# A change to a kernel

A Trainium2 kernel in Tile. Each change is traced through the code before it is run; then its result is given, and at the end why.

## The inputs

From the reference program:

~~~python
D_MODEL = 1024
BATCH = 1
SEQ = 1024
DEPTH = 1
DEC_BATCH = 8
DEC_SEQ = 16
PAST_LEN = 512
CHUNK = 64
LEFT_CHUNKS = 8
BAND = LEFT_CHUNKS * CHUNK
N_HEADS = 16
HEAD_DIM = 64
ATTN_WIDTH = N_HEADS * HEAD_DIM
ATTN_SCALE = HEAD_DIM ** -0.5
MAX_REL = 128
LRU_WIDTH = 1024
LRU_BLOCKS = 16
LRU_BLOCK = LRU_WIDTH // LRU_BLOCKS
CONV_W = 4
LRU_C = 8.0
PEER_HEADS = 8
N_KEYS = 128
N_EXPERTS = N_KEYS * N_KEYS
D_KEY = 256
HALF_KEY = D_KEY // 2
TOPK_HALF = 16
TOPK = 16
TOKEN_BLOCK = 128
EPS = 1e-6
NEG_INF = -1e30
IN_COLS = 3 * ATTN_WIDTH + 2 * LRU_WIDTH + 2 * D_MODEL
SPLITS = (ATTN_WIDTH, 2 * ATTN_WIDTH, 3 * ATTN_WIDTH, 3 * ATTN_WIDTH + LRU_WIDTH,
          3 * ATTN_WIDTH + 2 * LRU_WIDTH, 3 * ATTN_WIDTH + 2 * LRU_WIDTH + D_MODEL)
kernel_name = 'hybrid_stream_band_rglru_peer'
~~~

The reference program's inputs, by name, type and shape:

~~~text
x_prompt: float32 [1, 1024, 1024]
x_sample: float32 [8, 16, 1024]
cache_k: float32 [1, 8, 512, 16, 64]
cache_v: float32 [1, 8, 512, 16, 64]
state_conv: float32 [1, 8, 3, 1024]
state_lru: float32 [1, 8, 1024]
norm_mix: float32 [1, 1024]
w_in: float32 [1, 1024, 7168]
rel_table: float32 [1, 16, 257]
conv_w: float32 [1, 4, 1024]
conv_b: float32 [1, 1024]
lru_wr: float32 [1, 16, 64, 64]
lru_br: float32 [1, 1024]
lru_wi: float32 [1, 16, 64, 64]
lru_bi: float32 [1, 1024]
lru_lambda: float32 [1, 1024]
w_branch_attn: float32 [1, 1024, 1024]
w_branch_lru: float32 [1, 1024, 1024]
w_out: float32 [1, 1024, 1024]
norm_ffn: float32 [1, 1024]
peer_wq: float32 [1, 1024, 2048]
peer_keys1: float32 [1, 8, 128, 128]
peer_keys2: float32 [1, 8, 128, 128]
peer_u: float32 [1, 16384, 1024]
peer_v: float32 [1, 16384, 1024]
norm_final: float32 [1024]
~~~

## The kernel

This version passes the check below.

~~~python
from collections import deque
from contextlib import ExitStack
import numpy as np
import concourse.bass as bass
import concourse.tile as tile
from concourse import mybir
from concourse._compat import with_exitstack
F32 = mybir.dt.float32
U32 = mybir.dt.uint32
I32 = mybir.dt.int32
U16 = mybir.dt.uint16
F32R = mybir.dt.float32r
F16 = mybir.dt.float16
BF16 = mybir.dt.bfloat16
ACTF = mybir.ActivationFunctionType
ALU = mybir.AluOpType
AX = mybir.AxisListType
D = 1024
KT = 8
NPB = 8
SB = 8
NB = 9
TT = NB * 128
NH = 16
EPS = 1e-6
NEG = -1e30
LOW = -3e38
GELU_A = 0.044715
GELU_C = 0.7978845608028654
CQ, CK, CV, CX, CG, CGA, CGR = (8 * i for i in range(7))
GROUPS = ((0, 1), (2, 3, 4, SB), (5, 6, 7))
DENSE = (3, 4, SB, 7)
GATHER = (0, 1, 2, 5, 6)
ROW_BUFS = 6
RAW_BUFS = 4
S_BUFS = (10, 8, 8)
RATE = (0, 0.4, 1.9)
LO_DVE = (1, 3, 3, 3)
ECH = 4
def r32(ap):
    return ap.bitcast(F32R)
@with_exitstack
def kernel_body(ctx, tc, a):
    nc = tc.nc
    V, S, P, T = nc.vector, nc.scalar, nc.gpsimd, nc.tensor
    const = ctx.enter_context(tc.tile_pool(name="const", bufs=1))
    w_p = ctx.enter_context(tc.tile_pool(name="w", bufs=2))
    g_p = ctx.enter_context(tc.tile_pool(name="g", bufs=ROW_BUFS))
    res_p = ctx.enter_context(tc.tile_pool(name="res", bufs=1))
    sel_p = ctx.enter_context(tc.tile_pool(name="sel", bufs=1))
    tk = ctx.enter_context(tc.tile_pool(name="tk", bufs=1))
    sm_p = ctx.enter_context(tc.tile_pool(name="sm", bufs=4))
    dr_p = ctx.enter_context(tc.tile_pool(name="dr", bufs=1, space=bass.MemoryType.DRAM))
    ps_p = ctx.enter_context(tc.tile_pool(name="ps_p", bufs=2, space=bass.MemoryType.PSUM))
    ps_s = ctx.enter_context(tc.tile_pool(name="ps_s", bufs=3, space=bass.MemoryType.PSUM))
    ident = const.tile([128, 128], F32, name="ident")
    nc.sync.dma_start(ident, a["ident"])
    par = const.tile([128, 9, 8], F32, name="par")
    nc.sync.dma_start(par, a["par"])
    (CW0, CW1, CW2, CW3, C_B, B_R, B_I, LAM, GAIN) = range(9)
    far = const.tile([128, 16], F32, name="far")
    nc.sync.dma_start(far, a["far_p"])
    far_s = const.tile([128, 2], F32, name="far_s")
    nc.sync.dma_start(far_s, a["far_s"])
    iota = const.tile([128, 128], F16, name="iota")
    P.iota(iota, pattern=[[1, 128]], base=0, channel_multiplier=0, allow_small_or_imprecise_dtypes=True)
    xr_last = const.tile([128, 8, 3], F32, name="xr_last")
    h_last = const.tile([128, 8], F32, name="h_last")
    V.memset(xr_last, 0.0)
    V.memset(h_last, 0.0)
    st_conv = const.tile([128, 8, 8, 3], F32, name="st_conv")
    nc.sync.dma_start(st_conv, a["st_conv"])
    st_lru = const.tile([128, 8, 8], F32, name="st_lru")
    nc.sync.dma_start(st_lru, a["st_lru"])
    conv_s = const.tile([128, 8, 8, 3], F32, name="conv_s")
    lru_s = const.tile([128, 8, 8], F32, name="lru_s")
    hb = const.tile([128, 2, 8], F32, name="hb")
    V.tensor_scalar(hb, par[:, B_R:B_I + 1, :], 0.5, None, op0=ALU.mult)
    sp = const.tile([128, 8], F32, name="sp")
    t0 = const.tile([128, 8], F32, name="sp0")
    t1 = const.tile([128, 8], F32, name="sp1")
    t2 = const.tile([128, 8], F32, name="sp2")
    lam = par[:, LAM, :]
    V.tensor_scalar(t0, lam, -1.0, None, op0=ALU.mult)
    V.tensor_tensor(t1, lam, t0, op=ALU.min)
    S.activation(t1, t1, ACTF.Exp)
    V.tensor_scalar(t2, t1, 2.0, None, op0=ALU.add)
    V.reciprocal(t2, t2)
    V.tensor_tensor(t1, t1, t2, op=ALU.mult)
    V.tensor_tensor(t2, t1, t1, op=ALU.mult)
    V.memset(sp, 1.0 / 17.0)
    for n in (15, 13, 11, 9, 7, 5, 3, 1):
        V.tensor_tensor(sp, sp, t2, op=ALU.mult)
        V.tensor_scalar(sp, sp, 1.0 / n, None, op0=ALU.add)
    V.scalar_tensor_tensor(sp, t1, 2.0, sp, op0=ALU.mult, op1=ALU.mult)
    V.scalar_tensor_tensor(sp, t0, 0.0, sp, op0=ALU.max, op1=ALU.add)
    sp4 = const.tile([128, 8], F32, name="sp4")
    V.tensor_scalar(sp4, sp, 4.0, None, op0=ALU.mult)
    sp4n = const.tile([128, 8], F32, name="sp4n")
    V.tensor_scalar(sp4n, sp, -4.0, None, op0=ALU.mult)
    xt_d = {b: dr_p.tile([128, D], F32, name=f"xt_d{b}") for b in range(NB)}
    s_d = {b: dr_p.tile([8, 128, 2, 128], F32, name=f"s_d{b}") for b in range(NB)}
    e_d = {b: dr_p.tile([128, 128], I32, name=f"e_d{b}") for b in GATHER}
    g_d = {b: dr_p.tile([128, 128], F32, name=f"g_d{b}") for b in GATHER}
    tab_d = {b: dr_p.tile([128, 4, 128], F32, name=f"tab_d{b}") for b in DENSE}
    x2_d = {b: dr_p.tile([128, D], F32, name=f"x2_d{b}") for b in range(NB)}
    def rstd_of(ss, q_="", r=None):
        m = sm_p.tile([128, 1], F32, name="rs_m" + q_)
        V.tensor_scalar(m, ss, 1.0 / D, EPS, op0=ALU.mult, op1=ALU.add)
        if r is None:
            r = sm_p.tile([128, 1], F32, name="rs_r" + q_)
        S.activation(r, m, ACTF.Sqrt)
        V.reciprocal(r, r)
        q = sm_p.tile([128, 1], F32, name="rs_q" + q_)
        V.tensor_tensor(q, r, r, op=ALU.mult)
        V.tensor_tensor(q, q, m, op=ALU.mult)
        V.tensor_scalar(q, q, -0.5, 1.5, op0=ALU.mult, op1=ALU.add)
        V.tensor_tensor(r, r, q, op=ALU.mult)
        return r
    def ssq(x, junk, q_=""):
        ss = sm_p.tile([128, 1], F32, name="ss" + q_)
        S.activation(junk, x, ACTF.Square, accum_out=ss)
        return ss
    def split(hi, lo, src, eng):
        S.copy(r32(hi), src)
        eng.tensor_tensor(r32(lo), src, hi, op=ALU.subtract)
    nw = [0]
    phase = [0]
    def load_split(src, hi=None, lo=None, shape=(128, KT, 128)):
        raw = w_p.tile(list(shape), F32, name="raw", tag="raw", bufs=RAW_BUFS)
        nc.sync.dma_start(raw, src)
        if hi is None:
            hi = w_p.tile(list(shape), F32, name="hi", tag="hi")
            lo = w_p.tile(list(shape), F32, name="lo", tag="lo")
        nw[0] += 1
        split(hi, lo, raw, V if nw[0] % LO_DVE[phase[0]] == 0 else P)
        return hi, lo
    def mm3(out, l, r, first, last):
        (lh, ll), (rh, rl) = l, r
        T.matmul(out, r32(lh), r32(rh), start=first, stop=False)
        T.matmul(out, r32(lh), r32(rl), start=False, stop=False)
        T.matmul(out, r32(ll), r32(rh), start=False, stop=last)
    def proj(src, x, Tn):
        hi, lo = load_split(src)
        ps = ps_p.tile([128, Tn], F32, name="pp", tag="pp")
        for k in range(KT):
            mm3(ps, (hi[:, k, :], lo[:, k, :]), (x[:, 0, k, 0:Tn], x[:, 1, k, 0:Tn]), k == 0, k == KT - 1)
        return ps
    def transpose_in(x, dst, c0):
        pt = ps_s.tile([128, 8, 128], F32, name="tr", tag="S")
        for k in range(8):
            T.transpose(pt[:, k, :], x[:, k * 128:(k + 1) * 128], ident)
        split(dst[:, 0, :, c0:c0 + 128], dst[:, 1, :, c0:c0 + 128], pt, V)
    fill = deque()
    def tick(n=1):
        for _ in range(n):
            if fill:
                fill.popleft()()
    def mixer(mp, blocks, t0, rate, after):
        nb = len(blocks)
        Tn = nb * 128
        pb = [b for b in blocks if b < NPB]
        Tp = len(pb) * 128
        samp = SB in blocks
        due = [0.0]
        def scr(shape, name, dt=F32):
            return mp["s"].tile(shape, dt, name=name, tag="s")
        def pair(name):
            return mp["big"].tile([128, 2, KT, Tn], F32, name=name, tag="big")
        def pj(src, x):
            ps = proj(src, x, Tn)
            due[0] += rate
            while due[0] >= 1.0:
                due[0] -= 1.0
                tick()
            return ps
        xn = pair("xn")
        gain = w_p.tile([128, D], F32, name="gain", tag="raw", bufs=RAW_BUFS)
        nc.sync.dma_start(gain, a["norm_mix"].to_broadcast([128, D]))
        for i, b in enumerate(blocks):
            x = w_p.tile([128, D], F32, name="x", tag="hi")
            nc.sync.dma_start(x, a["x"][b])
            xs = w_p.tile([128, D], F32, name="xs", tag="lo")
            r = rstd_of(ssq(x, xs))
            V.scalar_tensor_tensor(xs, x, r, gain, op0=ALU.mult, op1=ALU.mult)
            transpose_in(xs, xn, i * 128)
        ol = pair("ol")
        def lru_in(c):
            ps = pj(a["w_in"][CX + c], xn)
            bd = mp["b"].tile([128, 2, 128], F32, name="bd")
            nc.sync.dma_start(bd, a["lru_bd"][c])
            xr = scr([128, 3 + Tn], "xr")
            xc = scr([128, Tn], "xc")
            V.tensor_copy(xr[:, 0:3], xr_last[:, c, :])
            S.copy(xr[:, 3:3 + Tp], ps[:, 0:Tp])
            if samp:
                xq = sm_p.tile([128, 8, 19], F32, name="xq", bufs=1)
                V.tensor_copy(xq[:, :, 0:3], st_conv[:, c])
                S.copy(xq[:, :, 3:19], ps[:, Tp:Tn].rearrange("p (s t) -> p s t", s=8))
            V.tensor_copy(xr_last[:, c, :], xr[:, Tp:Tp + 3])
            V.tensor_scalar(xc[:, 0:Tp], xr[:, 0:Tp], par[:, CW0, c:c + 1], par[:, C_B, c:c + 1],
                            op0=ALU.mult, op1=ALU.add)
            for i in range(1, 4):
                V.scalar_tensor_tensor(xc[:, 0:Tp], xr[:, i:i + Tp], par[:, CW0 + i, c:c + 1], xc[:, 0:Tp],
                                       op0=ALU.mult, op1=ALU.add)
            if samp:
                V.tensor_copy(conv_s[:, c], xq[:, :, 16:19])
                xcs = xc[:, Tp:Tn].rearrange("p (s t) -> p s t", s=8)
                V.tensor_scalar(xcs, xq[:, :, 0:16], par[:, CW0, c:c + 1], par[:, C_B, c:c + 1],
                                op0=ALU.mult, op1=ALU.add)
                for i in range(1, 4):
                    V.scalar_tensor_tensor(xcs, xq[:, :, i:i + 16], par[:, CW0 + i, c:c + 1], xcs,
                                           op0=ALU.mult, op1=ALU.add)
            return bd, xc
        def lru_gelu(c):
            ps = pj(a["w_in"][CG + c], xn)
            gb = mp["b"].tile([128, Tn], F32, name="gb", tag="qs", bufs=1)
            S.copy(gb, ps)
            q = scr([128, Tn], "gq")
            S.activation(q, gb, ACTF.Square)
            V.tensor_scalar(q, q, GELU_A, 1.0, op0=ALU.mult, op1=ALU.add)
            P.tensor_tensor(q, q, gb, op=ALU.mult)
            S.activation(q, q, ACTF.Tanh, scale=GELU_C)
            V.scalar_tensor_tensor(gb, q, 1.0, gb, op0=ALU.add, op1=ALU.mult)
            return gb
        def lru_gates(c, bd, xc, gb):
            pr = ps_p.tile([128, Tn], F32, name="pp", tag="pp")
            T.matmul(pr, bd[:, 0, :], xc, start=True, stop=True)
            tr = scr([128, Tn], "tr")
            S.activation(tr, pr, ACTF.Tanh, scale=0.5, bias=hb[:, 0, c:c + 1])
            pi = ps_p.tile([128, Tn], F32, name="pp", tag="pp")
            T.matmul(pi, bd[:, 1, :], xc, start=True, stop=True)
            ti = scr([128, Tn], "ti")
            S.activation(ti, pi, ACTF.Tanh, scale=0.5, bias=hb[:, 1, c:c + 1])
            av = scr([128, Tn], "av")
            S.activation(av, tr, ACTF.Exp, scale=sp4n[:, c:c + 1], bias=sp4n[:, c:c + 1])
            S.activation(tr, tr, ACTF.Tanh, scale=sp4[:, c:c + 1], bias=sp4[:, c:c + 1])
            V.scalar_tensor_tensor(xc, ti, 1.0, xc, op0=ALU.add, op1=ALU.mult)
            S.activation(ti, av, ACTF.Square)
            V.scalar_tensor_tensor(tr, ti, 1.0, tr, op0=ALU.add, op1=ALU.mult)
            S.activation(tr, tr, ACTF.Sqrt)
            V.scalar_tensor_tensor(xc, xc, 0.5, tr, op0=ALU.mult, op1=ALU.mult)
            h = ti
            V.tensor_tensor_scan(h[:, 0:Tp], av[:, 0:Tp], xc[:, 0:Tp], h_last[:, c:c + 1],
                                 op0=ALU.mult, op1=ALU.add)
            V.tensor_copy(h_last[:, c:c + 1], h[:, Tp - 1:Tp])
            if samp:
                bs = xc[:, Tp:Tn].rearrange("p (s t) -> p s t", s=8)[:, :, 0:1]
                as_ = av[:, Tp:Tn].rearrange("p (s t) -> p s t", s=8)[:, :, 0:1]
                ah = sm_p.tile([128, 8, 1], F32, name="ah")
                V.tensor_tensor(ah, as_, st_lru[:, c].unsqueeze(2), op=ALU.mult)
                V.tensor_tensor(bs, bs, ah, op=ALU.add)
                V.memset(as_, 0.0)
                V.tensor_tensor_scan(h[:, Tp:Tn], av[:, Tp:Tn], xc[:, Tp:Tn], 0.0,
                                     op0=ALU.mult, op1=ALU.add)
                V.tensor_copy(lru_s[:, c].unsqueeze(2),
                              h[:, Tp:Tn].rearrange("p (s t) -> p s t", s=8)[:, :, 15:16])
            V.scalar_tensor_tensor(h, h, 0.5, gb, op0=ALU.mult, op1=ALU.mult)
            split(ol[:, 0, c, :], ol[:, 1, c, :], h, V)
        st = lru_in(0)
        for c in range(KT):
            nxt = lru_in(c + 1) if c + 1 < KT else None
            lru_gates(c, *st, lru_gelu(c))
            st = nxt
        mr_d = dr_p.tile([KT, 128, Tn], F32, name=f"mr_d{blocks[0]}")
        def gate(col):
            pg = pj(a["w_in"][col], xn)
            tg = scr([128, Tn], "tg")
            S.activation(tg, pg, ACTF.Tanh, scale=0.5)
            return tg
        tgs = deque([gate(CGR), gate(CGR + 1)])
        for c in range(KT):
            tg = tgs.popleft()
            pm = pj(a["w_bl"][c], ol)
            V.scalar_tensor_tensor(tg, tg, 1.0, pm, op0=ALU.add, op1=ALU.mult)
            nc.sync.dma_start(mr_d[c], tg)
            if c + 2 < KT:
                tgs.append(gate(CGR + c + 2))
        oa = pair("oa")
        w0 = max(0, blocks[0] - 4)
        nprev = blocks[0] - w0
        q_d = dr_p.tile([8, 128, 128], F32, name="q_d") if samp else None
        def softmax(s, n, bias, near):
            if n > 512:
                sv, sn = s[:, :, 0:320], s[:, 1, 64:320]
            else:
                sv, sn = s[:, 0, 0:n], s[:, 0, n - near:n]
            V.tensor_tensor(sn, sn, bias, op=ALU.add)
            mx = sm_p.tile([128, 1], F32, name="mx")
            V.tensor_reduce(out=mx, in_=sv, axis=AX.XY if n > 512 else AX.X, op=ALU.max, negate=True)
            p = scr([128, n], "p")
            sm = sm_p.tile([128, 1], F32, name="sum")
            S.activation(p.rearrange("p (a c) -> p a c", a=2) if n > 512 else p, sv, ACTF.Exp, bias=mx,
                         accum_out=sm)
            V.reciprocal(sm, sm)
            S.activation(p, p, ACTF.Copy, scale=sm)
            return p
        def turn(s, p, n):
            pT = scr([128, n // 128, 128], "pT")
            nk = n // 128
            for m in range(2 if nk > 4 else 1):
                n0, n1 = 4 * m, min(4 * m + 4, nk)
                for k in range(n0, n1):
                    T.transpose(s[:, m, (k - n0) * 128:(k - n0 + 1) * 128], p[:, k * 128:(k + 1) * 128], ident)
                S.copy(pT[:, n0:n1, :].rearrange("p k q -> p (k q)"), s[:, m, 0:(n1 - n0) * 128])
            return pT
        def qkv(hp, st):
            c0 = nprev * 128
            def q_():
                pq = pj(a["w_in"][CQ + hp], xn)
                st["q"] = qT = scr([128, Tn], "qT")
                S.activation(qT, pq, ACTF.Copy, scale=0.125)
                if samp:
                    nc.scalar.dma_start(q_d[hp], qT[:, Tp:Tn])
                st["b"] = bias = mp["b"].tile([128, 2, 256], F32, name="bias")
                nc.sync.dma_start(bias, a["bias_p"][2 * hp:2 * hp + 2].rearrange("h p c -> p h c"))
                for e in range(2):
                    V.tensor_scalar(bias[:, e, :], bias[:, e, :], far[:, 2 * hp + e:2 * hp + e + 1], None,
                                    op0=ALU.subtract)
            def store(dst, src, order):
                for i, b in enumerate(blocks):
                    if i == 0 or b != blocks[i - 1] + 1:
                        n = 1
                        while i + n < nb and blocks[i + n] == b + n:
                            n += 1
                        nc.scalar.dma_start(dst(b, n).rearrange(order), src[:, nprev + i:nprev + i + n, :])
            def k_():
                st["k"] = kT = mp["kv"].tile([128, nprev + nb, 128], F32, name="kT")
                if nprev:
                    nc.sync.dma_start(kT[:, 0:nprev, :],
                                      a["k_all"][w0:w0 + nprev, hp].rearrange("b c t -> c b t"))
                pk = pj(a["w_in"][CK + hp], xn)
                S.copy(kT.rearrange("p b t -> p (b t)")[:, c0:c0 + Tn], pk)
                store(lambda b, n: a["k_all"][b:b + n, hp], kT, "b c t -> c b t")
            def v_():
                st["v"] = vv = mp["kv"].tile([128, nprev + nb, 128], F32, name="vv")
                if nprev:
                    nc.sync.dma_start(vv[:, 0:nprev, :],
                                      a["v_all"][w0:w0 + nprev, :, hp, :].rearrange("b t c -> t b c"))
                pv = pj(a["w_in"][CV + hp], xn)
                vT = scr([128, Tn], "vT")
                S.copy(vT, pv)
                pt = ps_p.tile([128, 4, 128], F32, name="tr", tag="pp")
                for i in range(nb):
                    T.transpose(pt[:, i, :], vT[:, i * 128:(i + 1) * 128], ident)
                S.copy(vv[:, nprev:nprev + nb, :], pt[:, 0:nb, :])
                store(lambda b, n: a["v_all"][b:b + n, :, hp, :], vv, "b t c -> t b c")
            return [q_, k_, v_]
        po_of = {}
        def prompt_unit(hp, st, i, b, e):
            kb0 = max(0, b - 4)
            nk = b - kb0 + 1
            n = nk * 128
            ko = (kb0 - w0) * 128
            r0 = 64 * e
            near = min(256, n)
            def first():
                s = ps_s.tile([128, 2, 512], F32, name="S", tag="S")
                nh = 320 if n > 512 else n
                kf = st["k"].rearrange("p b t -> p (b t)")
                for m in range(n // nh):
                    T.matmul(s[:, m, 0:nh], st["q"][r0:r0 + 64, i * 128:(i + 1) * 128],
                             kf[r0:r0 + 64, ko + m * nh:ko + (m + 1) * nh], start=True, stop=True)
                if b >= 4:
                    V.memset(s[64:128, 0, 0:64], NEG)
                return s, softmax(s, n, st["b"][:, e, 256 - near:256], near)
            def second(pT):
                if e == 0:
                    po_of[hp, i] = ps_p.tile([128, 128], F32, name="pp", tag="pp")
                po = po_of[hp, i]
                for k in range(nk):
                    T.matmul(po[r0:r0 + 64, :], st["v"][:, kb0 - w0 + k, r0:r0 + 64], pT[:, k, :],
                             start=(k == 0), stop=(k == nk - 1))
                if e == 1:
                    c1 = slice(i * 128, (i + 1) * 128)
                    split(oa[:, 0, hp, c1], oa[:, 1, hp, c1], po, V)
            return first, lambda s, p: turn(s, p, n), second
        held = {}
        def sample_unit(hg, sq):
            def load():
                if sq == 0:
                    held["k"] = mp["b"].tile([128, 4, 128], F32, name="kns", tag="kns", bufs=1)
                    nc.sync.dma_start(held["k"], a["k_all"][SB, hg * 4:hg * 4 + 4].rearrange("h c t -> c h t"))
                    held["v"] = mp["b"].tile([128, 4, 128], F32, name="vns", tag="vns", bufs=1)
                    nc.sync.dma_start(held["v"], a["v_all"][SB, :, hg * 4:hg * 4 + 4, :])
                    held["q"] = mp["b"].tile([128, 4, 128], F32, name="qs", tag="qs", bufs=1)
                    nc.sync.dma_start(held["q"], q_d[hg * 4:hg * 4 + 4].rearrange("h c t -> c h t"))
                    held["b"] = mp["b"].tile([128, 128], F32, name="bs1", tag="bs1", bufs=1)
                    nc.sync.dma_start(held["b"], a["bias_s1"][hg])
            def first():
                load()
                vns["v"] = held["v"]
                qbd = mp["b"].tile([128, 4, 32], F32, name="qbd")
                P.memset(qbd, 0.0)
                for e in range(2):
                    r0 = slice(64 * e, 64 * e + 64)
                    P.tensor_copy(qbd[r0, :, 16 * e:16 * e + 16], held["q"][r0, :, 16 * sq:16 * sq + 16])
                bs = mp["b"].tile([128, 256], F32, name="bs")
                nc.sync.dma_start(bs[:, 128:256], a["bias_s2"][hg, sq])
                P.tensor_copy(bs[:, 0:128], held["b"])
                V.tensor_scalar(bs, bs, far_s[:, hg:hg + 1], None, op0=ALU.subtract)
                s = ps_s.tile([128, 2, 512], F32, name="S", tag="S")
                for i in range(4):
                    r = slice(32 * i, 32 * i + 32)
                    ck = mp["c"].tile([128, 512], F32, name="ck", tag="c")
                    nc.sync.dma_start(ck, a["cache_k"][sq, hg * 4 + i])
                    for out, kk in ((s[r, 0, 0:320], ck[:, 0:320]), (s[r, 1, 0:192], ck[:, 320:512]),
                                    (s[r, 1, 192:320], held["k"][:, i, :])):
                        T.matmul(out, qbd[:, i, :], kk, start=True, stop=True, tile_position=(0, 32 * i))
                return s, softmax(s, 640, bs, 256)
            vns = {}
            def second(pT):
                po = ps_p.tile([128, 128], F32, name="pp", tag="pp")
                for i in range(4):
                    cv = mp["c"].tile([128, 4, 128], F32, name="cv", tag="c")
                    nc.sync.dma_start(cv, a["cache_v"][sq, hg * 4 + i])
                    for k in range(5):
                        T.matmul(po[32 * i:32 * i + 32, :], pT[:, k, 32 * i:32 * i + 32],
                                 cv[:, k, :] if k < 4 else vns["v"][:, i, :], start=(k == 0), stop=(k == 4),
                                 tile_position=(0, 32 * i))
                ob = scr([128, 128], "ob")
                S.copy(ob, po)
                pt = ps_p.tile([128, 4, 2, 16], F32, name="tr", tag="pp")
                T.transpose(pt.rearrange("p i e q -> p (i e q)"), ob, ident)
                for e in range(2):
                    r0 = slice(64 * e, 64 * e + 64)
                    c1 = slice(Tp + 16 * sq, Tp + 16 * sq + 16)
                    split(oa[r0, 0, hg * 4:hg * 4 + 4, c1], oa[r0, 1, hg * 4:hg * 4 + 4, c1],
                          pt[r0, :, e, :], V)
            return first, lambda s, p: turn(s, p, 640), second
        late = deque()
        def step(unit, between=()):
            old = late.popleft() if len(late) > 1 or unit is None else None
            if old:
                pT = old[0][1](*old[1])
            if unit:
                late.append((unit, unit[0]()))
            for f in between:
                f()
            if old:
                old[0][2](pT)
        tg_d = dr_p.tile([KT, 128, Tn], F32, name=f"tg_d{blocks[0]}")
        def gate_a(c):
            def go():
                nc.sync.dma_start(tg_d[c], gate(CGA + c))
            return go
        st = {}
        for f in qkv(0, st):
            f()
        for hp in range(8):
            units = [prompt_unit(hp, st, i, b, e) for i, b in enumerate(pb) for e in range(2)]
            if samp and hp >= 4:
                units += [sample_unit(0, 2 * (hp - 4)), sample_unit(0, 2 * (hp - 4) + 1)]
            st = {}
            more = deque(qkv(hp + 1, st) if hp < 7 else [gate_a(c) for c in range(2 if samp else KT)])
            n = len(more)
            for i, u in enumerate(units):
                k = (n * (i + 1)) // len(units) - (n * i) // len(units)
                step(u, [more.popleft() for _ in range(k)])
        if samp:
            for sq in range(8):
                step(sample_unit(1, sq), [gate_a(sq)] if sq >= 2 else ())
        while late:
            step(None)
        mg = pair("mg")
        for c in range(KT):
            tg = scr([128, Tn], "tg")
            nc.sync.dma_start(tg, tg_d[c])
            mr = scr([128, Tn], "mr")
            nc.sync.dma_start(mr, mr_d[c])
            pm = pj(a["w_ba"][c], oa)
            V.scalar_tensor_tensor(tg, tg, 1.0, pm, op0=ALU.add, op1=ALU.mult)
            P.tensor_tensor(tg, mr, tg, op=ALU.add)
            split(mg[:, 0, c, :], mg[:, 1, c, :], tg, V)
        xt2 = pair("xt2")
        x2T = []
        for c in range(KT):
            pm = pj(a["w_o"][c], mg)
            x2c = (mp["c"].tile([128, Tn], F32, name="x2c", tag="c") if c < 4 else
                   mp["kv"].tile([128, Tn], F32, name="x2c", tag=("kT", "vv")[c % 2]))
            x2T.append(x2c)
            xT = scr([128, Tn], "xT")
            nc.sync.dma_start(xT, a["xT"][c, :, t0:t0 + Tn])
            V.scalar_tensor_tensor(x2c, pm, 0.5, xT, op0=ALU.mult, op1=ALU.add)
            gc = par[:, GAIN, c:c + 1]
            S.activation(r32(xt2[:, 0, c, :]), x2c, ACTF.Copy, scale=gc)
            V.scalar_tensor_tensor(r32(xt2[:, 1, c, :]), x2c, gc, xt2[:, 0, c, :], op0=ALU.mult, op1=ALU.subtract)
        rs = []
        def tokens(i):
            b = blocks[i]
            pt = ps_s.tile([128, 8, 128], F32, name="tr", tag="S")
            for k in range(8):
                T.transpose(pt[:, k, :], x2T[k][:, i * 128:(i + 1) * 128], ident)
            hs = []
            ss = sm_p.tile([128, 2], F32, name="ss2")
            for m in range(2):
                x2 = scr([128, 512], "x2")
                S.copy(x2, pt[:, 4 * m:4 * m + 4, :].rearrange("p k t -> p (k t)"))
                nc.scalar.dma_start(x2_d[b][:, m * 512:m * 512 + 512], x2)
                sq = scr([128, 512], "sq")
                S.activation(sq, x2, ACTF.Square, accum_out=ss[:, m:m + 1])
                hs.append((x2, sq))
            V.tensor_tensor(ss[:, 0:1], ss[:, 0:1], ss[:, 1:2], op=ALU.add)
            r = mp["b"].tile([128, 1], F32, name=f"r{i}", bufs=1)
            rstd_of(ss[:, 0:1], "", r)
            rs.append(r)
            for m, (x2, xt) in enumerate(hs):
                V.scalar_tensor_tensor(xt, x2, r, gain[:, m * 512:m * 512 + 512], op0=ALU.mult, op1=ALU.mult)
                nc.scalar.dma_start(xt_d[b][:, m * 512:m * 512 + 512], xt)
        def wq(h):
            keys = mp["b"].tile([128, 2, 128], F32, name="keys", tag="bd")
            nc.sync.dma_start(keys, a["keysT"][h])
            qs = []
            for hf in range(2):
                pq = pj(a["wq"][2 * h + hf], xt2)
                q = scr([128, Tn], "pq")
                S.copy(q, pq)
                qs.append(q)
            return keys, qs
        def scores(h, keys, qs):
            for i, b in enumerate(blocks):
                if i % 2 == 0:
                    so = mp["b"].tile([128, 2, 2, 128], F32, name="so", tag=("kns", "vns")[i // 2], bufs=1)
                sc = ps_p.tile([128, 2, 128], F32, name="pp", tag="pp")
                for hf in range(2):
                    T.matmul(sc[:, hf, :], qs[hf][:, i * 128:(i + 1) * 128], keys[:, hf, :], start=True, stop=True)
                S.activation(so[:, i % 2], sc, ACTF.Copy, scale=rs[i])
                nc.scalar.dma_start(s_d[b][h], so[:, i % 2])
        gain = w_p.tile([128, D], F32, name="gain", tag="raw", bufs=RAW_BUFS)
        nc.sync.dma_start(gain, a["norm_ffn"].to_broadcast([128, D]))
        prev = wq(0)
        for i in range(nb):
            tokens(i)
        for h in range(8):
            nxt = wq(h + 1) if h < 7 else None
            scores(h, *prev)
            if h in after:
                after[h]()
            prev = nxt
    def select(b):
        st = {}
        def head(h):
            def go():
                if h == 0:
                    st["v"] = tk.tile([128, 2, 8, 16], F32, name="val")
                    st["i"] = tk.tile([128, 2, 8, 16], U16, name="idx")
                sc = tk.tile([128, 2, 128], F32, name="sc", bufs=2)
                nc.sync.dma_start(sc, s_d[b][h])
                for hf in range(2):
                    v, ix = st["v"][:, hf], st["i"][:, hf]
                    V.max(v[:, h, 0:8], sc[:, hf, :])
                    V.max_index(ix[:, h, 0:8], v[:, h, 0:8], sc[:, hf, :])
                    V.match_replace(sc[:, hf, :], v[:, h, 0:8], sc[:, hf, :], LOW)
                    V.max(v[:, h, 8:16], sc[:, hf, :])
                    V.max_index(ix[:, h, 8:16], v[:, h, 8:16], sc[:, hf, :])
            return go
        def candidates():
            v1, v2 = st["v"][:, 0], st["v"][:, 1]
            st["c"] = cand = tk.tile([128, 8, 64], F32, name="cand")
            for dst, a0, na, nbb in ((0, 0, 1, 16), (16, 1, 3, 8), (40, 4, 4, 4), (56, 8, 8, 1)):
                V.tensor_tensor(
                    cand[:, :, dst:dst + na * nbb].rearrange("p h (a b) -> p h a b", a=na),
                    v1[:, :, a0:a0 + na].unsqueeze(3).to_broadcast([128, 8, na, nbb]),
                    v2[:, :, 0:nbb].unsqueeze(2).to_broadcast([128, 8, na, nbb]), op=ALU.add)
            st["ts"] = tk.tile([128, 8, 16], F32, name="ts")
            st["tp"] = tk.tile([128, 8, 16], U32, name="tp")
        def pick(h0):
            def go():
                ts, tp, cand = st["ts"], st["tp"], st["c"]
                for h in range(h0, h0 + 4):
                    V.max(ts[:, h, 0:8], cand[:, h, :])
                    V.max_index(tp[:, h, 0:8], ts[:, h, 0:8], cand[:, h, :])
                    V.match_replace(cand[:, h, :], ts[:, h, 0:8], cand[:, h, :], LOW)
                    V.max(ts[:, h, 8:16], cand[:, h, :])
                    V.max_index(tp[:, h, 8:16], ts[:, h, 8:16], cand[:, h, :])
            return go
        def ranks():
            tpf = st["tp"].rearrange("p h k -> p (h k)")
            pf = tk.tile([128, 128], F32, name="pf")
            V.tensor_copy(pf, tpf)
            m1 = tk.tile([128, 128], F32, name="m1")
            m2 = tk.tile([128, 128], F32, name="m2")
            m3 = tk.tile([128, 128], F32, name="m3")
            V.tensor_scalar(m1, pf, 16.0, None, op0=ALU.is_ge)
            V.tensor_scalar(m2, pf, 40.0, None, op0=ALU.is_ge)
            V.tensor_scalar(m3, pf, 56.0, None, op0=ALU.is_ge)
            st["ra"] = ra = tk.tile([128, 128], F32, name="ra")
            st["rb"] = rb = tk.tile([128, 128], F32, name="rb", tag="pf")
            sh = tk.tile([128, 128], U32, name="sh")
            tf = tk.tile([128, 128], F32, name="tf")
            def comb(out, c0, c1, c2, c3):
                V.tensor_scalar(tf, m1, float(c1), float(c0), op0=ALU.mult, op1=ALU.add)
                V.scalar_tensor_tensor(tf, m2, float(c2), tf, op0=ALU.mult, op1=ALU.add)
                V.scalar_tensor_tensor(out, m3, float(c3), tf, op0=ALU.mult, op1=ALU.add)
            comb(sh, 15, -8, -4, -3)
            V.tensor_tensor(sh, tpf, sh, op=ALU.bitwise_and)
            V.tensor_copy(rb, sh)
            comb(sh, 4, -1, -1, -2)
            V.tensor_tensor(sh, tpf, sh, op=ALU.logical_shift_right)
            comb(ra, 0, -1, -5, -42)
            V.tensor_tensor(ra, ra, sh, op=ALU.add)
        def lookup(hf):
            def go():
                rk = st["ra"] if hf == 0 else st["rb"]
                xf = tk.tile([128, 8, 16], F32, name=f"xf{hf}", tag=f"m{1 + 2 * hf}")
                V.tensor_copy(xf, st["i"][:, hf])
                st["e", hf] = res = tk.tile([128, 8, 16], F32, name=f"i{hf}", tag=("m2", "tf")[hf])
                for q in range(2):
                    oh = tk.tile([128, 4, 16, 16], BF16, name="oh", tag="cand")
                    V.tensor_tensor(oh.rearrange("p h k r -> p (h k) r"),
                                    rk[:, 64 * q:64 * q + 64].unsqueeze(2).to_broadcast([128, 64, 16]),
                                    iota[:, 0:16].unsqueeze(1).to_broadcast([128, 64, 16]), op=ALU.is_equal)
                    V.tensor_tensor(oh, oh, xf[:, 4 * q:4 * q + 4].unsqueeze(2).to_broadcast([128, 4, 16, 16]),
                                    op=ALU.mult)
                    V.tensor_reduce(out=res[:, 4 * q:4 * q + 4, :], in_=oh, axis=AX.X, op=ALU.add)
            return go
        def weights():
            ts = st["ts"]
            ii = [st["e", hf].rearrange("p h k -> p (h k)") for hf in range(2)]
            g = tk.tile([128, 8, 16], F32, name="gd", tag="pf")
            V.tensor_tensor(g, ts, ts[:, :, 0:1].to_broadcast([128, 8, 16]), op=ALU.subtract)
            S.activation(g, g, ACTF.Exp)
            sm = tk.tile([128, 8], F32, name="gs")
            V.tensor_reduce(out=sm, in_=g, axis=AX.X, op=ALU.add)
            V.reciprocal(sm, sm)
            V.tensor_tensor(g, g, sm.unsqueeze(2).to_broadcast([128, 8, 16]), op=ALU.mult)
            gf = g.rearrange("p h k -> p (h k)")
            if b in DENSE:
                fill.insert(0 if b == DENSE[3] else min(3, len(fill)), lambda: tables(ii, gf))
            else:
                ei = tk.tile([128, 128], I32, name="ei", tag="ra")
                V.scalar_tensor_tensor(ei, ii[0], 128.0, ii[1], op0=ALU.mult, op1=ALU.add)
                nc.sync.dma_start(e_d[b], ei)
                nc.sync.dma_start(g_d[b], gf)
        def tables(ii, gf):
            pt = ps_p.tile([128, 4, 128], F32, name="tr", tag="pp")
            for n, src in enumerate((ii[0], ii[1], gf)):
                T.transpose(pt[:, n, :], src, ident)
            tab = tk.tile([128, 4, 128], F32, name="tab", tag="cand")
            S.copy(tab[:, 0:2, :], pt[:, 0:2, :])
            gh = tk.tile([128, 128], F16, name="gh")
            S.activation(gh, pt[:, 2, :], ACTF.Copy, scale=16384.0)
            V.tensor_copy(tab[:, 2, :], gh)
            V.scalar_tensor_tensor(tab[:, 3, :], pt[:, 2, :], 16384.0, tab[:, 2, :],
                                   op0=ALU.mult, op1=ALU.subtract)
            rc = tk.tile([128, 128], F32, name="rc", tag="m1")
            V.tensor_scalar(rc, tab[:, 2, :], 1e-30, None, op0=ALU.max)
            V.reciprocal(rc, rc)
            V.tensor_tensor(tab[:, 3, :], tab[:, 3, :], rc, op=ALU.mult)
            nc.sync.dma_start(tab_d[b], tab)
        return ([head(h) for h in range(8)] + [candidates, pick(0), pick(4), ranks, lookup(0), lookup(1), weights])
    def finish(b, x2, tmp, q_=""):
        r = rstd_of(ssq(x2, tmp, q_), q_)
        nc.sync.dma_start(tmp, a["norm_final"].to_broadcast([128, D]))
        V.scalar_tensor_tensor(x2, x2, r, tmp, op0=ALU.mult, op1=ALU.mult)
        nc.sync.dma_start(a["y"][b], x2)
    def gather_rows(table, ei, j):
        t = g_p.tile([128, D], F32, name="row", tag="g")
        P.indirect_dma_start(out=t, out_offset=None, in_=table,
                             in_offset=bass.IndirectOffsetOnAxis(ap=ei[:, j:j + 1], axis=0))
        return t
    def gather(b):
        ei = sel_p.tile([128, 128], I32, name="ei")
        nc.sync.dma_start(ei, e_d[b])
        hh = sel_p.tile([128, 128], F32, name="hh")
        xt = res_p.tile([128, D], F32, name="xt")
        nc.sync.dma_start(xt, xt_d[b])
        for j in range(128):
            u = gather_rows(a["peer_u"], ei, j)
            V.scalar_tensor_tensor(u, u, 1.0, xt, op0=ALU.mult, op1=ALU.mult, accum_out=hh[:, j:j + 1])
        g = sel_p.tile([128, 128], F32, name="gw")
        nc.sync.dma_start(g, g_d[b])
        x2 = res_p.tile([128, D], F32, name="x2")
        nc.sync.dma_start(x2, x2_d[b])
        q = sel_p.tile([128, 128], F32, name="q")
        if b in GROUPS[2]:
            S.activation(q, hh, ACTF.Gelu_apprx_tanh)
            V.tensor_tensor(q, q, g, op=ALU.mult)
        else:
            V.tensor_tensor(q, hh, hh, op=ALU.mult)
            V.tensor_scalar(q, q, GELU_A, 1.0, op0=ALU.mult, op1=ALU.add)
            V.tensor_tensor(q, q, hh, op=ALU.mult)
            S.activation(q, q, ACTF.Tanh, scale=GELU_C)
            V.scalar_tensor_tensor(q, q, 1.0, hh, op0=ALU.add, op1=ALU.mult)
            V.scalar_tensor_tensor(q, q, 0.5, g, op0=ALU.mult, op1=ALU.mult)
        for j in range(128):
            v = gather_rows(peer_v, ei, j)
            V.scalar_tensor_tensor(x2, v, q[:, j:j + 1], x2, op0=ALU.mult, op1=ALU.add)
        tmp = g_p.tile([128, D], F32, name="yf", tag="g")
        finish(b, x2, tmp, "g")
    peer_v = a["peer_v"].rearrange("e p d -> (e p) d")
    NCH = 4 * len(DENSE)
    G_d = dr_p.tile([NCH, 128, 128, 32], F32, name="G_d")
    def build_g(gp, b):
        n0 = 4 * DENSE.index(b)
        st = {}
        def part(c, t4):
            def go():
                if c == 0 and t4 == 0:
                    st["t"] = gp["st"].tile([128, 4, 128], F32, name="tab")
                    nc.sync.dma_start(st["t"], tab_d[b])
                if t4 == 0:
                    st["s"] = gp["st"].tile([128, 128, 32], F32, name="st")
                tab, sg = st["t"], st["s"]
                oh = gp["oh"].tile([128, 4, 3, 128], F16, name="oh1")
                for j in range(4):
                    t = c * 32 + t4 * 4 + j
                    P.tensor_scalar(oh[:, j, 0, :], iota, tab[:, 1, t:t + 1], None, op0=ALU.is_equal)
                    V.tensor_scalar(oh[:, j, 1, :], iota, tab[:, 0, t:t + 1], tab[:, 2, t:t + 1],
                                    op0=ALU.is_equal, op1=ALU.mult)
                    S.activation(oh[:, j, 2, :], oh[:, j, 1, :], ACTF.Copy, scale=tab[:, 3, t:t + 1])
                later.append(lambda: products(c, t4, oh, sg))
                if len(later) > 1:
                    later.popleft()()
            return go
        def products(c, t4, oh, sg):
            pg = ps_p.tile([128, 4, 128], F32, name="pg", tag="pp")
            for j in range(4):
                for n in range(2):
                    T.matmul(pg[:, j, :], oh[:, j, 0, :], oh[:, j, 1 + n, :], start=(n == 0), stop=(n == 1))
            S.activation(sg[:, :, t4 * 4:t4 * 4 + 4].rearrange("p i t -> p t i"), pg, ACTF.Copy,
                         scale=2.0 ** -14)
            if t4 == 7:
                nc.sync.dma_start(G_d[n0 + c], sg)
        later = deque()
        return [part(c, t4) for c in range(4) for t4 in range(8)] + [lambda: later.popleft()()]
    def dense(dp):
        nd = len(DENSE)
        Td = nd * 128
        xt2 = dp["x"].tile([128, 2, KT, Td], F32, name="xd")
        accs = []
        for i, b in enumerate(DENSE):
            x = w_p.tile([128, D], F32, name="xt", tag="lo")
            nc.sync.dma_start(x, xt_d[b])
            transpose_in(x, xt2, i * 128)
            acc = dp["x"].tile([128, D], F32, name=f"acc{i}")
            nc.sync.dma_start(acc, x2_d[b])
            accs.append(acc)
        def u_phase(e, gt):
            tick(2)
            ps = ps_p.tile([128, Td], F32, name="pp", tag="pp")
            hi, lo = load_split(a["peer_ut"][e])
            for k in range(KT):
                mm3(ps, (hi[:, k, :], lo[:, k, :]), (xt2[:, 0, k, :], xt2[:, 1, k, :]), k == 0, k == KT - 1)
            wh = dp["w"].tile([128, Td], F32, name="wh")
            wl = dp["w"].tile([128, Td], F32, name="wl")
            w = dp["w"].tile([128, Td], F32, name="wf", bufs=1)
            S.activation(w, ps, ACTF.Gelu_apprx_tanh)
            w3 = w.rearrange("p (c t) -> p c t", t=32)
            V.tensor_tensor(w3, w3, gt[:, :, e % ECH, :], op=ALU.mult)
            split(wh, wl, w, V)
            return wh, wl
        def load_v(e):
            vh = dp["v"].tile([128, D], F32, name="vh")
            vl = dp["v"].tile([128, D], F32, name="vl")
            return load_split(a["peer_v"][e], vh, vl, (128, D))
        def load_g(c):
            gt = dp["g"].tile([128, NCH, ECH, 32], F32, name="gt")
            nc.sync.dma_start(gt, G_d[:, :, c * ECH:(c + 1) * ECH, :].rearrange("n p i t -> p n i t"))
            return gt
        kept = [ps_s.tile([128, 2, 512], F32, name="S", tag="S") for _ in range(2)]
        def v_phase(c, ws, vs):
            for i in (2, 0, 3, 1):
                held = i < len(kept)
                po = kept[i] if held else ps_s.tile([128, 2, 512], F32, name="S", tag="S")
                c1 = slice(i * 128, i * 128 + 128)
                for n, ((wh, wl), (vh, vl)) in enumerate(zip(ws, vs)):
                    for q, (l, r) in enumerate(((wh, vh), (wh, vl), (wl, vh))):
                        for m in range(2):
                            T.matmul(po[:, m, :], r32(l[:, c1]), r32(r[:, m * 512:m * 512 + 512]),
                                     start=(n == 0 and q == 0 and (c == 0 or not held)),
                                     stop=(n == ECH - 1 and q == 2 and (c == nch - 1 or not held)))
                if not held or c == nch - 1:
                    V.tensor_tensor(accs[i], accs[i], po.rearrange("p m c -> p (m c)"), op=ALU.add)
        nch = 128 // ECH
        gt = load_g(0)
        ws, vs = [u_phase(0, gt)], [load_v(0)]
        for c in range(nch):
            for e in range(c * ECH + 1, (c + 1) * ECH):
                ws.append(u_phase(e, gt))
                vs.append(load_v(e))
            nxt = []
            if c + 1 < nch:
                gt = load_g(c + 1)
                nxt = [u_phase((c + 1) * ECH, gt)]
            v_phase(c, ws, vs)
            ws = nxt
            vs = [load_v((c + 1) * ECH)] if nxt else []
        for i, b in enumerate(DENSE):
            out = w_p.tile([128, D], F32, name="yo", tag="hi")
            finish(b, accs[i], out)
    es_g = ExitStack()
    gp = {}
    for n, blocks in enumerate(GROUPS):
        phase[0] = n
        if n == 2:
            gp["st"] = es_g.enter_context(tc.tile_pool(name="st", bufs=1, side="right", reuse_waits="tile"))
            gp["oh"] = es_g.enter_context(tc.tile_pool(name="oh", bufs=2, side="right", reuse_waits="tile"))
            for b in DENSE[0:3]:
                fill.extend(build_g(gp, b))
        with ExitStack() as es:
            mp = {}
            for nm, bufs in (("big", 2), ("s", S_BUFS[n]), ("kv", 2), ("b", 2), ("c", 5 if SB in blocks else 4)):
                mp[nm] = es.enter_context(tc.tile_pool(name=f"{nm}{n}", bufs=bufs, reuse_waits="tile"))
            late = select(DENSE[3]) if n == 2 else []
            mixer(mp, blocks, sum(len(g) for g in GROUPS[:n]) * 128, RATE[n], dict(enumerate(late[:8])))
        if late:
            fill.extendleft(late[:7:-1])
            fill.extend(build_g(gp, DENSE[3]))
        tick(10 ** 6)
        for b in blocks:
            if b != DENSE[3]:
                fill.extend(select(b))
    es_g.close()
    with ExitStack() as es:
        dp = {nm: es.enter_context(tc.tile_pool(name=f"d{nm}", bufs=bufs, reuse_waits="tile"))
              for nm, bufs in (("x", 1), ("w", ECH + 1), ("v", ECH), ("g", 2))}
        phase[0] = 3
        dense(dp)
    for b in GATHER:
        gather(b)
    nc.sync.dma_start(a["conv_p"], xr_last)
    nc.sync.dma_start(a["lru_p"], h_last)
    nc.sync.dma_start(a["conv_s"], conv_s)
    nc.sync.dma_start(a["lru_s"], lru_s)
def layout(inp):
    f = np.float32
    inp = {k: np.asarray(v) for k, v in inp.items()}
    def wt(w):
        n = w.shape[1] // 128
        return np.ascontiguousarray(w.reshape(8, 128, n, 128).transpose(2, 1, 0, 3))
    def pc(v):
        return v.reshape(8, 128).T
    d = {}
    d["x"] = np.concatenate([inp["x_prompt"].reshape(8, 128, D), inp["x_sample"].reshape(1, 128, D)])
    order = [b for g in GROUPS for b in g]
    d["xT"] = np.ascontiguousarray(d["x"][order].reshape(TT, 8, 128).transpose(1, 2, 0))
    d["ident"] = np.eye(128, dtype=f)
    cw = inp["conv_w"][0]
    d["par"] = np.ascontiguousarray(np.stack(
        [pc(cw[i]) for i in range(4)]
        + [pc(inp["conv_b"][0]), pc(inp["lru_br"][0]), pc(inp["lru_bi"][0]), pc(inp["lru_lambda"][0]),
           pc(inp["norm_ffn"].reshape(D))], axis=1))
    d["norm_mix"] = inp["norm_mix"].reshape(1, D)
    tab = inp["rel_table"][0]
    d["far_p"] = np.ascontiguousarray(np.broadcast_to(tab[:, 256], (128, 16)))
    i = np.arange(128)[:, None]
    j = np.arange(256)[None, :]
    bias = tab[:, np.clip(i + 128 - j, -128, 128) + 128]
    bias[:, 0:64, 192:256] = NEG
    d["bias_p"] = np.ascontiguousarray(bias)
    rows = np.arange(128)
    hl, qi = rows // 16, rows % 16
    heads = np.stack([hg * 8 + hl for hg in range(2)])
    d["far_s"] = np.ascontiguousarray(tab[heads, 256].T)
    kpos = 384 + np.arange(128)
    ix = np.clip(512 + qi[:, None] - kpos[None, :], -128, 128) + 128
    d["bias_s1"] = np.ascontiguousarray(tab[heads[:, :, None], ix[None]])
    b2 = np.full((2, 8, 128, 128), NEG, f)
    ix2 = qi[:, None] - np.arange(16)[None, :] + 128
    new = tab[heads[:, :, None], ix2[None]]
    for s in range(8):
        b2[:, s, :, 16 * s:16 * s + 16] = new
    d["bias_s2"] = b2
    d["norm_ffn"] = inp["norm_ffn"].reshape(1, D)
    d["norm_final"] = inp["norm_final"].reshape(1, D)
    sc = inp["state_conv"][0]
    d["st_conv"] = np.ascontiguousarray(sc.reshape(8, 3, 8, 128).transpose(3, 2, 0, 1))
    d["st_lru"] = np.ascontiguousarray(inp["state_lru"][0].reshape(8, 8, 128).transpose(2, 1, 0))
    d["w_in"] = wt(inp["w_in"][0])
    d["w_ba"] = wt(inp["w_branch_attn"][0])
    d["w_bl"] = wt(inp["w_branch_lru"][0])
    d["w_o"] = wt(inp["w_out"][0])
    d["wq"] = wt(inp["peer_wq"][0])
    bd = np.zeros((8, 128, 2, 128), f)
    for n, w in enumerate((inp["lru_wr"][0], inp["lru_wi"][0])):
        for c in range(8):
            for e in range(2):
                bd[c, 64 * e:64 * e + 64, n, 64 * e:64 * e + 64] = w[2 * c + e]
    d["lru_bd"] = bd
    d["keysT"] = np.ascontiguousarray(
        np.stack([inp["peer_keys1"][0], inp["peer_keys2"][0]], axis=1).transpose(0, 3, 1, 2))
    ck = inp["cache_k"][0]
    d["cache_k"] = np.ascontiguousarray(ck.reshape(8, 512, 8, 128).transpose(0, 2, 3, 1))
    d["cache_v"] = np.ascontiguousarray(
        inp["cache_v"][0].reshape(8, 4, 128, 8, 128).transpose(0, 3, 2, 1, 4))
    d["peer_u"] = inp["peer_u"][0]
    d["peer_ut"] = np.ascontiguousarray(inp["peer_u"][0].reshape(128, 128, 8, 128).transpose(0, 3, 2, 1))
    d["peer_v"] = inp["peer_v"][0].reshape(128, 128, D)
    return d
_OUTS = {
    "y": (NB, 128, D), "k_all": (NB, 8, 128, 128), "v_all": (NB, 128, 8, 128),
    "conv_p": (128, 8, 3), "lru_p": (128, 8), "conv_s": (128, 8, 8, 3), "lru_s": (128, 8, 8),
}
def kernel(**inputs):
    import concourse.bacc as bacc
    from concourse.bass_utils import run_bass_kernel_spmd
    arrays = layout(inputs)
    nc = bacc.Bacc("TRN2", target_bir_lowering=False, num_devices=1)
    aps = {k: nc.dram_tensor(k, v.shape, mybir.dt.from_np(v.dtype), kind="ExternalInput").ap()
           for k, v in arrays.items()}
    for k, s in _OUTS.items():
        aps[k] = nc.dram_tensor(k, s, F32, kind="ExternalOutput").ap()
    with tile.TileContext(nc) as tc:
        kernel_body(tc, aps)
    o = run_bass_kernel_spmd(nc, [arrays], core_ids=[0]).results[0]
    y = np.asarray(o["y"])
    k = np.asarray(o["k_all"]).transpose(0, 3, 1, 2).reshape(TT, D)
    v = np.asarray(o["v_all"]).reshape(TT, D)
    c = np.ascontiguousarray
    def rows(m, lo, hi, shape):
        return c(m[lo:hi]).reshape(shape)
    return (
        c(y[:8]).reshape(1, 1024, D), c(y[8]).reshape(8, 16, D),
        rows(k, 512, 1024, (1, 1, 512, 16, 64)), rows(v, 512, 1024, (1, 1, 512, 16, 64)),
        c(np.asarray(o["conv_p"]).transpose(2, 1, 0)).reshape(1, 1, 3, D),
        c(np.asarray(o["lru_p"]).T).reshape(1, 1, D),
        rows(k, 1024, 1152, (1, 8, 16, 16, 64)), rows(v, 1024, 1152, (1, 8, 16, 16, 64)),
        c(np.asarray(o["conv_s"]).transpose(2, 3, 1, 0)).reshape(1, 8, 3, D),
        c(np.asarray(o["lru_s"]).transpose(2, 1, 0)).reshape(1, 8, D),
    )
~~~

## The check

Each version is built for the chip and then run in the instruction-level simulator with its race detector on. The run must end, and the outputs must be finite and agree with the reference within bounds. A version can fail by a data race, a semaphore race, a deadlock, NaN or inf, wrong values, a read of memory that it has not written, or a refusal by the build. The simulator fills memory that was never written with NaN and refuses most reads of bytes that still belong to an earlier tile. Tile gives a tile its slot at its first write; tiles of one tag take their slots in the order in which the code first writes them, while other ready work may be reordered; a deadlock over slots is found when the kernel is built.

## Change 1, to the kernel above

~~~diff
--- before.py
+++ after.py
@@ -28,13 +28,14 @@
 GELU_A = 0.044715
 GELU_C = 0.7978845608028654
 CQ, CK, CV, CX, CG, CGA, CGR = (8 * i for i in range(7))
-GROUPS = ((0, 1), (2, 3, 4, SB), (5, 6, 7))
-DENSE = (3, 4, SB, 7)
+GROUPS = ((0, 1, SB), (2, 3, 4), (5, 6, 7))
+DENSE = (SB, 3, 4, 7)
 GATHER = (0, 1, 2, 5, 6)
 ROW_BUFS = 6
 RAW_BUFS = 4
-S_BUFS = (10, 8, 8)
-RATE = (0, 0.4, 1.9)
+S_BUFS = (9, 8, 8)
+SELECT = ((0, SB, 1), (3, 4, 2), (5, 6))
+RATE = (0, 1.0, 1.4)
 LO_DVE = (1, 3, 3, 3)
 ECH = 4
 def r32(ap):
@@ -791,26 +792,29 @@
             finish(b, accs[i], out)
     es_g = ExitStack()
     gp = {}
+    late = []
     for n, blocks in enumerate(GROUPS):
         phase[0] = n
-        if n == 2:
-            gp["st"] = es_g.enter_context(tc.tile_pool(name="st", bufs=1, side="right", reuse_waits="tile"))
-            gp["oh"] = es_g.enter_context(tc.tile_pool(name="oh", bufs=2, side="right", reuse_waits="tile"))
-            for b in DENSE[0:3]:
-                fill.extend(build_g(gp, b))
+        if n:
+            if not gp:
+                gp["st"] = es_g.enter_context(tc.tile_pool(name="st", bufs=1, side="right", reuse_waits="tile"))
+                gp["oh"] = es_g.enter_context(tc.tile_pool(name="oh", bufs=2, side="right", reuse_waits="tile"))
+            for b in GROUPS[n - 1]:
+                if b in DENSE:
+                    fill.extend(build_g(gp, b))
         with ExitStack() as es:
             mp = {}
             for nm, bufs in (("big", 2), ("s", S_BUFS[n]), ("kv", 2), ("b", 2), ("c", 5 if SB in blocks else 4)):
                 mp[nm] = es.enter_context(tc.tile_pool(name=f"{nm}{n}", bufs=bufs, reuse_waits="tile"))
-            late = select(DENSE[3]) if n == 2 else []
+            if n == 2 and DENSE[3] in blocks:
+                late = select(DENSE[3])
             mixer(mp, blocks, sum(len(g) for g in GROUPS[:n]) * 128, RATE[n], dict(enumerate(late[:8])))
         if late:
             fill.extendleft(late[:7:-1])
             fill.extend(build_g(gp, DENSE[3]))
         tick(10 ** 6)
-        for b in blocks:
-            if b != DENSE[3]:
-                fill.extend(select(b))
+        for b in SELECT[n]:
+            fill.extend(select(b))
     es_g.close()
     with ExitStack() as es:
         dp = {nm: es.enter_context(tc.tile_pool(name=f"d{nm}", bufs=bufs, reuse_waits="tile"))
~~~

### Trace

1. The diff, hunk by hunk.
   - `GROUPS` moves SB from the second group to the first. All groups now have three blocks, so Tn = 384 everywhere.
   - `DENSE` becomes (8, 3, 4, 7). This sets the `G_d` rows and the `accs` order.
   - `S_BUFS` is (9, 8, 8): tag "s" in group 0 has nine slots.
   - `SELECT` gives the order of queued selections. `RATE` is (0, 1.0, 1.4).
   - Driver loop: `late = []` is hoisted. The `st` and `oh` pools open at n = 1. Builds are queued for dense blocks of the previous group. `late` is filled only at n = 2. The closing extend follows `SELECT[n]`.

2. Group 0, (0, 1, 8), indices. pb = [0, 1], Tp = 256, Tn = 384, w0 = 0, nprev = 0. `xq` takes `ps[:, Tp:Tn]`, columns 256 to 383, viewed as 8 × 16. The prompt scan uses 0:256 and `h[:, Tp - 1:Tp]`. `store` finds runs 0–1 and 8, so it writes k_all[0:2] from kT 0:2 and k_all[8] from kT 2:3. The sample output goes to `Tp + 16 * sq`, at most 256 + 112 + 16 = 384. The 384-column fp32 projection is 1536 bytes, inside the 2 KiB bank the Trainium skill allows one matmul. All ranges stay in bounds.

3. Are sample heads loaded before they exist? `sample_unit(0, 0)` comes at hp = 4. By then `qkv(0..4)` has been emitted, and its load reads k_all[SB, 0:4], v_all[SB] heads 0–3 and q_d[0:4]. hg = 1 starts after hp = 7, with heads 4–7 stored. At hp = 7, `range(2 if samp else KT)` gives gates 0 and 1, and sq = 2..7 gives the other six. `tg_d` is therefore full before the merge reads it.

4. Groups 1 and 2. Group 1 is (2, 3, 4): w0 = 0, nprev = 2, kT has five blocks, c0 = 256 and writes end at 640. Block 4 has kb0 = 0, n = 640, ko = 0, reads 0:640. The previous blocks come from k_all[0:2], written in group 0. Group 2 is unchanged: w0 = 1, nprev = 4, seven blocks. t0 is 0, 384, 768. Does `xT` agree? `layout` builds `order` from the same `GROUPS`, so it does.

5. Recurrent state. `xr_last` and `h_last` pass 0,1 → 2,3,4 → 5,6,7 in prompt order. The sample path uses `st_conv` and `st_lru` and writes `conv_s` and `lru_s` once. SB appears in one group only, so the state is not disturbed.

6. Space in group 0, compared with the passing second group (Tn 512, samp). "big" falls from 2 × 32 KiB to 2 × 24 KiB. "s" grows from 8 to 9 slots of 2560 bytes, plus 2560. "kv" falls from 4 × 3072 to 4 × 1536. "b" and "c" do not grow. The sum shrinks, and `gp` is not yet open. Group 1 now holds `st` (18 KiB) and `oh` (6 KiB), like the passing third group, with Tn = 384, S_BUFS 8 and the same "b" and "c", but smaller kv (2560 against 3584 per slot). It is below an accepted total.

7. Slots of tag "s". In lru: two xc, one xr or gq, then tr, ti, av, at most six. In attention: the current and next qT, the remaining p, the new p, a pT, and one of vT, tg or ob, about seven. In `tokens`: two q from `wq(0)` and up to four halves, six. Against 9 and 8 slots, no tile needs a slot whose release lies behind it.

8. bufs=1 tags of the sample path. At step (1, 0), `load` writes new vns while `second` of (0, 6) and (0, 7) still must read the old one. Can that block? The readers need pT and cv, and a slot of tag "pp" for `po`. The new unit's scores need kns, qs and bs1, whose old readers were emitted in `first` of (0, 7). Nothing the old readers need depends on the new vns, and ready work may pass it. No cycle.

9. Fill at n = 1. After group 0: select(0), select(8), select(1), 45 items; then build_g(8), 33. `weights` of 8 inserts `tables` at index min(3, 15) = 3, hence after heads 0–2 of select(1). Do those heads overwrite what `tables` reads? They write val, idx, sc; `ii` sits in m2 and tf, `gf` in pf, which `ranks` of select(1) writes later. The "cand" tile for `tab` precedes `candidates` of select(1). So tab_d[8] is emitted before part(0, 0) of build_g(8) loads it.

10. Fill at n = 2: select(3), select(4), select(2), build(3), build(4): 45 + 66 + 2 tables = 113. tables(3) lands within select(4), tables(4) within select(2), both before their builds. A mixer makes 96 `pj` calls, so group 1's 79 items end inside it.
   Then `after[0]` in group 2, head 0 of select(7), rewrites val and idx (bufs 1). It comes after 80 + 4 calls, about 117 ticks, so all 113 items are gone. The selections stand first in the queue anyway.

11. After group 2, `late[:7:-1]` with extendleft restores candidates..weights in order; build(7) follows; tables(7) is inserted at 0. `tick(10 ** 6)` drains before `es_g.close()`. select(5) and select(6) then run in dense, 30 items against 256 ticks, ahead of `gather`. For n < 2, `late` is empty, so `if late:` is skipped. Every block has one selection: 0, 8, 1, 3, 4, 2, 5, 6 and 7 through `late`.

12. `G_d` rows. n0 is 0 for 8, 4 for 3, 8 for 4, 12 for 7: sixteen rows, all written. `dense` loads xt_d and x2_d in the same DENSE order, columns i*128 match `gt` rows 4i..4i+3, and `finish(b, accs[i], out)` matches. The reorder is consistent.

13. PSUM tag "pp", two slots. In group 1 an open `po` (e = 0 written), a projection `ps` and a ticked `pg` can be three. With six units, `(3 * (i + 1)) // 6` puts q_, k_, v_ at i = 1, 3, 5, with po open. Does `pg` wait for ever? `ps` has a reader (`S.copy(..., pk)` or the like) that needs neither pg nor po; it may be placed ahead, freeing a slot. `tables(8)` is the 34th item, so it falls at call 34, in `k_` of hp 0, with no po open. In group 2 the tables fall at calls 14 and 26, before attention. No cycle appears.

14. `gp` over two groups. The right-side pools outlive the group 1 pools. `later` is per build, and its final lambda pops the last product, so `sg` of block 8 is stored before block 3's. `sg` is passed as an argument, not reread from `st["s"]`, so part(c + 1, 0) replacing the handle does not redirect products(c, 7).

15. Weighing. No fault was found. The riskiest new access is build_g(8) reading `tab_d[8]` during group 1, closed by `fill.insert(... min(3, len(fill)) ...)`, which places `tables` ahead of the queued build. What remains uncertain is slot order in "pp" under the new tick alignment. The forecast is a pass.

Verdict before the run: it passes the check (chance of passing: 87 in 100).

### Result

The version passed the check.

## Why change 1 passed

A near version produced NaN or inf:

~~~text
NonfiniteError: tab_d8_168 has 65536 nan elements, 100%
~~~

From that version to this one:

~~~diff
--- before.py
+++ after.py
@@ -35,4 +35,5 @@
 RAW_BUFS = 4
 S_BUFS = (9, 8, 8)
+SELECT = ((0, SB, 1), (3, 4, 2), (5, 6))
 RATE = (0, 1.0, 1.4)
 LO_DVE = (1, 3, 3, 3)
@@ -813,7 +814,6 @@
             fill.extend(build_g(gp, DENSE[3]))
         tick(10 ** 6)
-        for b in blocks:
-            if b in GATHER or not late:
-                fill.extend(select(b))
+        for b in SELECT[n]:
+            fill.extend(select(b))
     es_g.close()
     with ExitStack() as es:
~~~

The place most easily broken is the first read of `tab_d[SB]`, in `part(0, 0)` of `build_g`, now queued already at n = 1. Its only writer, `tables`, is not queued in advance: `weights` puts it in with `fill.insert(0 if b == DENSE[3] else min(3, len(fill)), ...)`, three items ahead. That is early enough only if at least three other items stand between `weights` of the block and its build.

`SELECT = ((0, SB, 1), ...)` provides them. When `weights` of 8 runs, the 15 items of `select(1)` and the 33 of the build remain, so `tables` runs after heads 0 to 2 of `select(1)`.

The near version queued `for b in blocks`, that is 0, 1, 8, since `late` was empty. There `weights` of 8 is the last selection item, the queue holds only the build, and position 3 falls behind `part(0, 0)`, whose DMA thus reads `tab_d[8]` before any write. The message fits: 65536 is 128 × 4 × 128, the whole table, all NaN. The order comes from the code, the NaN fill from the check's statement. The passing kernel's second group queued 2, 3, 4, 8 with all three builds behind, the build of 3 first, so position 3 was early enough.

On a chip. No chip run of this version is shown, and a pass in the simulator leaves that open.

The trace in hindsight. The forecast was right. Step 9 decided it, by placing `tables` behind three heads of `select(1)`.

Step 9's "min(3, 15)" is false: the 33 build items are already queued, so `len(fill)` is 48; the minimum is 3 either way. Step 15's "closed by `fill.insert(... min(3, len(fill)) ...)`" is true here but incomplete: the failing near version holds that line too, and what closes the risk is that line together with the order 0, SB, 1 in `SELECT`.

Recounts of 79 items against 96 calls, call 34, 113 items against about 117 ticks, and 30 against 256 agree. Step 7 counts live tiles only roughly; the pass settles it, and the "pp" doubt of steps 13 and 15, for the build and the simulator.

To carry over. When a change reorders a work queue in which one item inserts another at a fixed distance, count the items left between the inserter and the first reader; here three non-build items had to remain after `weights` of the block built first.
